# A change to a kernel

A Trainium2 kernel in Tile. Each change is traced through the code before it is run; then its result is given, and at the end why.

## The inputs

From the reference program:

~~~python
D_MODEL = 1024
BATCH = 1
SEQ = 512
DEPTH = 1
NSA_HEADS = 8
NSA_KV_GROUPS = 2
NSA_HEAD_DIM = 64
CMP_LEN = 32
CMP_STRIDE = 16
CMP_HIDDEN = 256
SEL_BLOCK = 64
SEL_TOPK = 16
WINDOW = 512
MLA_HEADS = 8
MLA_NOPE = 64
MLA_ROPE = 32
MLA_V = 64
MLA_Q_RANK = 384
MLA_KV_RANK = 256
ROPE_THETA = 10000.0
D_FF = 4 * D_MODEL
Q_BLOCK = 128
EPS = 1e-6
FORCE_BONUS = 1000.0
NSA_HG = NSA_HEADS // NSA_KV_GROUPS
NSA_Q_DIM = NSA_HEADS * NSA_HEAD_DIM
NSA_KV_DIM = NSA_KV_GROUPS * NSA_HEAD_DIM
IN_SPLITS = (NSA_Q_DIM, NSA_KV_DIM, NSA_KV_DIM, NSA_KV_DIM, NSA_KV_DIM, NSA_KV_DIM, NSA_KV_DIM,
             3 * NSA_HEADS, MLA_Q_RANK, MLA_KV_RANK, MLA_ROPE, D_MODEL, D_MODEL)
IN_DIM = sum(IN_SPLITS)
MIX_WIDTH = D_MODEL
M_HEADS = 4
M_HEAD_DIM = (MIX_WIDTH // 2) // M_HEADS
M_WIDTH = M_HEADS * M_HEAD_DIM
CONV_WIDTH = 4
CHUNK = 64
D_HEADS = 4
D_HEAD_DIM = (MIX_WIDTH // 2) // (2 * D_HEADS)
D_WIDTH = D_HEADS * 2 * D_HEAD_DIM
P_HEADS = 8
N_KEYS = 128
P_TOPK = 16
def setup_inputs(seed=0):
    out = dict(first_inputs(seed))
    for name, value in second_inputs(seed + 1).items():
        if name != "x":
            out[name + "_2"] = value
    return out
def setup_inputs(seed=0):
    import zlib
    import numpy as np
    out = dict(_drawn_inputs(seed))
    spreads = {}
    factors = {'b_ada': 3.286,
     'g_mix': 4.855,
     'pe_ck': 8.0,
     'w_ck1': 2.669,
     'pe_cv': 6.224,
     'g_cq': 8.0,
     'g_ckv': 8.0,
     'ada_b_2': 3.416,
     'norm1_g_2': 8.0,
     'conv_b_2': 25.184,
     'mlstm_norm_g_2': 8.0,
     'lambda_q1_2': 3.866,
     'lambda_k1_2': 3.61,
     'lambda_q2_2': 4.738,
     'lambda_k2_2': 4.072,
     'diff_norm_g_2': 8.0,
     'norm2_g_2': 8.0,
     'peer_w_query_2': 3.432,
     'peer_sub_keys_2': 3.425,
     'peer_u_2': 3.867,
     'peer_v_2': 3.453,
     'final_g_2': 8.416}
    for name, (base, spread) in spreads.items():
        noise = np.random.default_rng([zlib.crc32(name.encode()), seed]).standard_normal(out[name].shape)
        drawn = base * np.exp(spread * noise) if base else spread * noise
        out[name] = __import__('jax').numpy.asarray(drawn.astype(out[name].dtype))
    for name, factor in factors.items():
        out[name] = (out[name] * factor).astype(out[name].dtype)
    return out
~~~

## The kernel

This version passes the check below. Parts that the changes do not touch are left out, as marked.

~~~python
import math
from contextlib import ExitStack
import numpy as np
import concourse.bacc as bacc
import concourse.bass as bass
import concourse.tile as tile
from concourse import mybir
from concourse.bass_utils import run_bass_kernel_spmd
FT = mybir.dt.float32
FR = mybir.dt.float32r
BF = mybir.dt.bfloat16
I32 = mybir.dt.int32
U32 = mybir.dt.uint32
AF = mybir.ActivationFunctionType
OP = mybir.AluOpType
# ... lines 16 to 19 left out
D = 1024
KD = D // 128
NT = S // 128
# ... lines 23 to 34 left out
def host_constants():
# ... lines 36 to 39 left out
    kk = np.arange(512) - 384
# ... lines 41 to 48 left out
    c["qtab"] = np.concatenate([np.ones((64, S), f), cc, ss], 0).astype(f)
# ... lines 50 to 87 left out
V1 = [("b_ada", 48), ("c", 8), ("g_mix", 8), ("g_mlp", 8), ("g_final", 8), ("g_cq", 3), ("g_ckv", 2),
      ("pe_ck", 16), ("pe_cv", 16)]
V2 = [("ada_b_2", 48), ("c_2", 8), ("norm1_g_2", 8), ("norm2_g_2", 8), ("conv_w_2", 32), ("conv_b_2", 8), ("mlstm_norm_g_2", 4),
      ("diff_norm_g_2", 1)]
class K:
    def __init__(self, tc, A, offs, tap):
        self.tc, self.nc, self.A, self.offs, self.tap = tc, tc.nc, A, offs, tap
        self.es = ExitStack()
        self.n = 0
    def pool(self, name, bufs=1, side=None, space=None, es=None):
# ... lines 98 to 105 left out
    def base(self):
# ... lines 107 to 110 left out
        self.wraw = self.pool("wraw", 2, es=self.w_es)
        self.wsp = self.pool("wsp", 4, es=self.w_es)
        self.ada_es = ExitStack()
        self.adap = self.pool("ada", 1, es=self.ada_es)
        self.psum_es = None
        self.psum("ps1", mm=3, sc=2, tp=2, av=1)
# ... lines 117 to 119 left out
        self.ones = self.const.tile([128, 128], FT, name="ones")
        nc.gpsimd.memset(self.ones, 1.0)
        self.eps = self.const.tile([128, 1], FT, name="eps")
        nc.gpsimd.memset(self.eps, EPS)
# ... lines 124 to 128 left out
        self.ps = self.pool(name, 1, space=PSUM, es=self.psum_es)
        self.banks = banks
    def bank(self, tag="mm"):
        return self.ps.tile([128, 512], FT, name=tag, tag=tag, bufs=self.banks[tag])
# ... lines 133 to 136 left out
    def vecs(self, spec, name):
        nc = self.nc
        n = sum(k for _, k in spec)
        rows = self.wraw.tile([128, 8, 256], FT, name="wraw", tag="wraw").rearrange("p a b -> p (a b)")[:, :128]
        if n < 128:
            nc.gpsimd.memset(rows, 0.0)
        nc.scalar.dma_start(rows[:n, :], self.A[name])
        o, where = 0, {}
        for v, k in spec:
            where[v] = o
            o += k
        ps = self.bank("tp")
        nc.tensor.transpose(ps[:, :128], rows, self.ident)
        cols = self.const.tile([128, 128], FT, name=name + "c")
        nc.scalar.copy(cols, ps[:, :128])
        return {v: cols[:, where[v]:where[v] + k] for v, k in spec}
# ... lines 153 to 177 left out
        t = self.wraw.tile([128, 8, 256], FT, name="wraw", tag="wraw")
# ... lines 179 to 190 left out
    def projT(self, unit, rhs, tag="mm", order=None):
        ps = self.bank(tag)
# ... lines 193 to 198 left out
    def proj_fresh(self, units, rhs, order=FRESH, last=True, pss=None, fresh=False):
        fresh = fresh or pss is None
        pss = pss or [self.bank("mm") for _ in units]
        for k in order:
            for u, ps in zip(units, pss):
                self.mm3(ps[:u[0].shape[2], :], (u[0][:, k, :], u[1][:, k, :]), (rhs[0][:, k, :], rhs[1][:, k, :]),
                         fresh and k == order[0], last and k == order[-1])
        return pss
    def warm(self, func, after):
        self.nc.scalar.activation(self.junk1, after, func, scale=0.0)
    def ada(self, w, bias, ccol, mod, parts, pool=None, bufs=3):
        nc = self.nc
        pool = pool or self.adap
        for p in parts:
            acc = pool.tile([128, 512], FT, name="adacc", tag="adacc", bufs=1 if bufs < 4 else 2)
            for k in range(KD):
                t = pool.tile([128, 512], FT, name="adraw", tag="adraw", bufs=bufs)
                nc.sync.dma_start(t, w[k * 128:(k + 1) * 128, p * 512:(p + 1) * 512])
                if k == 0:
                    nc.vector.tensor_scalar(acc, t, ccol[:, 0:1], None, op0=OP.mult)
                else:
                    nc.vector.scalar_tensor_tensor(acc, t, ccol[:, k:k + 1], acc, op0=OP.mult, op1=OP.add)
                if k < KD - 1:
                    yield
            ps = self.bank("tp")
            for m in range(4):
                nc.tensor.transpose(ps[:, m * 128:(m + 1) * 128], acc[:, m * 128:(m + 1) * 128], self.ident)
            sl = slice(p * 4, p * 4 + 4)
            nc.vector.tensor_reduce(mod[:, sl], ps.rearrange("p (m n) -> p m n", m=4), AX, OP.add)
            nc.vector.tensor_tensor(mod[:, sl], mod[:, sl], bias[:, sl], OP.add)
            yield
    def run(self, gen, n=1):
        for _ in range(n):
            if next(gen, 0) == 0:
                return
    def acol(self, sc, g, name, ks=(0, KD)):
# ... lines 235 to 238 left out
    def square(self, x, pool, scale=None, tag="sq", bufs=2):
        sq = pool.tile([128, 512], FT, name="sq", tag=tag, bufs=bufs)[:, :x.shape[1]]
        kw = {} if scale is None else {"scale": scale}
        self.nc.scalar.activation(sq, x, AF.Square, **kw)
        return sq
    def sq_add(self, acc, x, pool, first, **kw):
        if first:
            s = kw.get("scale")
            self.nc.scalar.activation(acc, x, AF.Square, **({} if s is None else {"scale": s}))
            return
        sq = self.square(x, pool, **kw)
        self.nc.vector.tensor_tensor(acc, acc, sq, OP.add)
    def colsum(self, *accs, tag="sc", ts=(0, NT), n=128):
        nc = self.nc
        ps = self.bank(tag)
        for t in range(*ts):
            for i, acc in enumerate(accs):
                nc.tensor.matmul(ps[:, t * 128:t * 128 + n], acc[:, t * 128:(t + 1) * 128], self.ones[:, :n],
                                 start=i == 0, stop=i == len(accs) - 1)
        return ps.rearrange("p (t n) -> p t n", t=NT)[:, slice(*ts), 0]
    def rsq(self, s, n, pool, name):
        nc = self.nc
        r = pool.tile([128, s.shape[1]], FT, name=name)
        nc.scalar.activation(r, s, AF.Sqrt, bias=self.eps, scale=1.0 / n)
        nc.vector.reciprocal(r, r)
        return r
    def bcast(self, r, tag="sc"):
        ps = self.bank(tag)
        n = r.shape[1]
        for t in range(n):
            self.nc.tensor.matmul(ps[:, t * 128:(t + 1) * 128], r[:, t:t + 1].to_broadcast([128, 128]), self.ident,
                                  start=True, stop=True)
        return ps[:, :n * 128]
    def norm_mod(self, x, a, sh, rb, hT, pool, ts=(0, NT), ks=range(KD)):
        nc = self.nc
        sl = slice(ts[0] * 128, ts[1] * 128)
        n = sl.stop - sl.start
        for k in ks:
            t = pool.tile([128, n], FT, name="hn", tag="hn", bufs=3)
            nc.vector.scalar_tensor_tensor(t, x[:, k, sl], a[:, k:k + 1], rb, op0=OP.mult, op1=OP.mult)
            hi, lo = hT[0][:, k, sl], hT[1][:, k, sl]
            if k % 2 == 0:
                nc.scalar.activation(hi, t, AF.Identity, bias=sh[:, k:k + 1])
                nc.vector.scalar_tensor_tensor(lo, t, sh[:, k:k + 1], hi, op0=OP.add, op1=OP.subtract)
            else:
                h = pool.tile([128, n], FT, name="hf", tag="hf", bufs=2)
                nc.scalar.activation(h, t, AF.Identity, bias=sh[:, k:k + 1])
# ... lines 286 to 292 left out
    def turn(self, tail, rhs, evac, sums, root, norm, first, hT):
# ... lines 294 to 296 left out
        for i, u in tail:
            ps = self.bank("mm")
            self.part(ps, u, rhs, ks, sl[0], True, True)
            evac(i, ps, 0)
        for n, (i, u) in enumerate(tail):
            ps = self.bank("mm")
# ... lines 303 to 314 left out
        pss = [self.bank("mm" if n < 2 else "av") for n in range(len(first))]
        order = self.FRESH
        for n, k in enumerate(order):
            for u, ps in zip(units, pss):
# ... lines 319 to 325 left out
        for u, ps in zip(units[2:], pss[2:]):
            self.part(ps, u, hT, order, sl[0], True, True)
        for n, k in enumerate(order):
            for u, ps in zip(units, pss):
                self.part(ps, u, hT, [k], sl[1], n == 0, n == KD - 1)
        return pss
def softmax_head(kk, pool, q, k, rows, T, bias, scale, sums):
    nc = kk.nc
    n = (T + 1) * 128
    sc = kk.bank("sc")
    for i, (a, b) in enumerate(((0, 0), (0, 1), (1, 0))):
        nc.tensor.matmul(sc[:, :n], q[a][rows, T * 128:(T + 1) * 128], k[b][rows, :n], start=i == 0, stop=i == 2)
    P = pool.tile([128, S], FT, name="P", tag="P", bufs=PB)
    nm = pool.tile([128, 1], FT, name="nm", tag="nm", bufs=6)
    nc.vector.tensor_tensor_reduce(P[:, :n], sc[:, :n], bias[:, 384 - T * 128:512], -scale, 3e38,
                                   OP.add, OP.min, nm)
    nc.scalar.activation(P[:, :n], P[:, :n], AF.Exp, bias=nm, scale=-1.0, accum_out=sums)
    return P
def stack_q(nc, q, ps, rows, scale):
    other = slice(64 - rows.start, 128 - rows.start)
    nc.scalar.activation(q[rows, :], ps[rows, :], AF.Copy, scale=scale)
    nc.vector.scalar_tensor_tensor(q[other, :], ps[rows, :], scale, q[rows, :], op0=OP.mult, op1=OP.subtract)
def stack_k(nc, t, ps, rows):
    for o in (0, 64):
        nc.scalar.copy(t[0][o:o + 64, :], ps[rows, :])
    for o in (0, 64):
        nc.vector.tensor_tensor(t[1][o:o + 64, :], ps[rows, :], t[0][rows, :], OP.subtract)
def transposed(kk, pool, P, T, eng):
    nc = kk.nc
    n = (T + 1) * 128
    tp = kk.bank("tp")
    for b in range(T + 1):
        nc.tensor.transpose(tp[:, b * 128:(b + 1) * 128], P[:, b * 128:(b + 1) * 128], kk.ident)
    Pt = pool.tile([128, S], FT, name="Pt", tag="Pt", bufs=3)
    if eng == "act":
        nc.scalar.copy(Pt[:, :n], tp[:, :n])
    else:
        nc.vector.tensor_copy(Pt[:, :n], tp[:, :n])
    return Pt
def out_T(kk, o, oT, T, pool):
    nc = kk.nc
    tp = kk.bank("tp")
    for c in range(4):
        nc.tensor.transpose(tp[:, c * 128:(c + 1) * 128], o[:, c * 128:(c + 1) * 128], kk.ident)
    v = tp.rearrange("p (c n) -> p c n", c=4)
    kk.split_to(oT[0][:, :, T * 128:(T + 1) * 128], oT[1][:, :, T * 128:(T + 1) * 128], v)
def block1(kk, stop=None):
# ... lines 373 to 379 stand in the diff
        nc.sync.dma_start(t, A[which])
        return {n: t[:, o:o + w] for n, (o, w) in kk.offs[which].items()}
    h = kk.h = tuple(kk.hp.tile([128, KD, S], FR, name="h" + n) for n in "hl")
    win = A["w_in"]
    with ExitStack() as es:
        xp = kk.pool("xp", 1, es=es, side="right")
        xT = xp.tile([128, KD, S], FT, name="xT")
        man = tc.manual_schedule()
        man.__enter__()
# ... lines 389 to 399 stand in the diff
            if k % 2 == 0:
                raws["t"] = kk.wraw.tile([128, 8, 256], FT, name="wraw", tag="wraw")
            raws[k] = raws["t"].rearrange("p a b -> p (a b)")[:, k % 2 * 768:k % 2 * 768 + 768]
            nc.sync.dma_start(raws[k], wide[k * 128:k * 128 + 128, :])
        us = {}
        rest = [xp.tile([128, KD, 256], FR, name="rest" + n) for n in "hl"]
        def w_split(k):
            if k % 2 == 0:
                us["t"] = [kk.wsp.tile([128, 8, 128], FR, name="w" + n, tag="w" + n).rearrange("p a b -> p (a b)")
                           for n in "hl"]
            u = [t[:, k % 2 * 512:k % 2 * 512 + 512] for t in us["t"]]
            r = [t[:, k, :] for t in rest]
            nc.scalar.copy(u[0], raws[k][:, :512])
            nc.scalar.copy(r[0], raws[k][:, 512:])
            nc.gpsimd.tensor_tensor(u[1], raws[k][:, :512], u[0], OP.subtract)
# ... lines 415 to 503 stand in the diff
    npool = kk.pool("nsa", 1, es=np_es, side="right")
    cp_es = ExitStack()
    cp = kk.pool("cmp", 1, es=cp_es)
    xj = {}
    for i, nm in enumerate("kv"):
        x = xj[nm] = cp.tile([128, 16, 96], FT, name="xj" + nm)
        nc.gpsimd.memset(x, 0.0)
        for g in range(2):
            t = cp.tile([128, S], FT, name=f"kk{nm}{g}", tag="kk", bufs=2)
            nc.gpsimd.memset(t[64:128, S - 32:S], 0.0)
            nc.scalar.copy(t[0:64, :], pss[i][g * 64:g * 64 + 64, :])
            nc.vector.tensor_copy(t[64:128, 0:S - 1], pss[i][g * 64:g * 64 + 64, 1:S])
            v = t.rearrange("p (c j a) -> p j c a", j=8, a=2)
            for half in range(2):
                nc.vector.tensor_tensor(x[:, half * 8:half * 8 + 8, g * 32:g * 32 + 31], v[:, :, half:half + 31, 0],
                                        v1[f"pe_c{nm}"][:, half * 8:half * 8 + 8, None].to_broadcast([128, 8, 31]),
                                        OP.add)
    ada = kk.ada(A["w_ada"], v1["b_ada"], v1["c"], mod, range(4, 12))
    kz, vr = {}, {}
    for nm, c0 in (("s", 768), ("w", 1024)):
        kk.run(ada, 2)
        if nm == "w":
            C = consts(npool, "consts1")
        ps = pss[2 if nm == "s" else 4]
        for g in range(2):
            t = kz[nm, g] = [npool.tile([128, S], FR, name=f"k{n}{nm}{g}") for n in "hl"]
            stack_k(nc, t, ps, slice(g * 64, g * 64 + 64))
        ps = pss[3 if nm == "s" else 5]
        vt = npool.tile([128, S], FT, name="vt", tag="sneg", bufs=3)
        nc.scalar.copy(vt, ps)
        ps = kk.bank("tp")
        for t in range(NT):
            nc.tensor.transpose(ps[:, t * 128:(t + 1) * 128], vt[:, t * 128:(t + 1) * 128], kk.ident)
        v = npool.tile([128, NT, 128], FT, name="vr" + nm)
        nc.vector.tensor_copy(v, ps.rearrange("p (t n) -> p t n", t=NT))
        vr[nm] = v
    qp = {}
    for jj in range(2):
        t = kk.wraw.tile([128, 8, 256], FT, name="wraw", tag="wraw")
        v = t.rearrange("p k (g c) -> p k g c", g=2)
        for g in range(2):
            nc.sync.dma_start(v[:, :, g, :], win[:, g * 256 + jj * 128:g * 256 + jj * 128 + 128]
                              .rearrange("(k p) n -> p k n", p=128))
        for j2 in range(2):
# ... lines 548 to 551 left out
            for g in range(2):
                q = qp[g, j] = npool.tile([128, S], FR, name=f"q{g}{j}")
                rows = slice(g * 64, g * 64 + 64)
                stack_q(nc, q, ps, rows, C["qs"][rows, j:j + 1])
    C.update(consts(ao, "consts2"))
    raw = kk.wraw.tile([128, 8, 256], FT, name="wraw", tag="wraw")
# ... lines 558 to 563 left out
    ps = kk.projT(kk.wunit(raw[:, :, 0:128]), h)
# ... lines 565 to 568 left out
    pk = kk.bank("mm")
# ... lines 570 to 573 left out
    ps = kk.bank("tp")
# ... lines 575 to 580 left out
    for nm in "kv":
        w2 = cp.tile([128, 2, 64], FT, name="w2" + nm)
        nc.sync.dma_start(w2, A[f"w_c{nm}2"].rearrange("(j p) n -> p j n", p=128))
        hps = [kk.bank("mm") for _ in range(2)]
        for half in range(2):
            w1 = kk.wload(A[f"w_c{nm}1"], 0, 256, k0=half * 8)
            for j2 in range(8):
                j = half * 8 + j2
# ... lines 589 to 591 left out
        if nm == "k":
# ... lines 593 to 598 left out
            ps = kk.bank("mm")
# ... lines 600 to 604 left out
        else:
# ... lines 606 to 613 left out
            for g in range(2):
                ps = kk.bank("mm")
# ... lines 616 to 618 left out
                nc.vector.tensor_tensor(vcbd[g].rearrange("p (r n) -> p r n", r=4), ps[:, :256].rearrange("p (r n) -> p r n", r=4),
                                        C["bdv"][:, :, None].to_broadcast([128, 4, 64]), OP.mult)
# ... lines 621 to 623 left out
    def compressed(T):
        q0 = T * 128
        o = npool.tile([128, S], FT, name="o", tag="o", bufs=2)
        sc = kk.bank("mm")
# ... lines 628 to 636 left out
        nc.vector.tensor_tensor(c8, c8, C["cnd"][:, None, T * 32:(T + 1) * 32].to_broadcast([128, 8, 32]), OP.add)
        cf = cs.rearrange("p j g c -> p (j g c)")
        nc.vector.tensor_tensor(c8, c8, C["csl"][:, :, None].to_broadcast([128, 8, 32]), OP.mult)
# ... lines 640 to 642 left out
        nc.vector.tensor_tensor(c8, c8, mx[:, :, None].to_broadcast([128, 8, 32]), OP.subtract)
# ... lines 644 to 647 left out
        nc.vector.reciprocal(sm, sm)
# ... lines 649 to 651 left out
        nc.vector.tensor_tensor(cn.rearrange("p g j c -> p j g c"), cs,
                                sm.rearrange("p (j g) -> p j g", g=2)[:, :, :, None].to_broadcast([128, 4, 2, 32]),
                                OP.mult)
        cpt = npool.tile([128, 2, 128], FT, name="cpt", tag="cpt", bufs=1)
        tp = kk.bank("mm")
        for g in range(2):
            nc.tensor.transpose(tp[:, g * 128:(g + 1) * 128], cn[:, g].rearrange("p j c -> p (j c)"), kk.ident)
        nc.scalar.copy(cpt, tp[:, :256].rearrange("p (g n) -> p g n", g=2))
        av = kk.bank("mm")
        for g in range(2):
            nc.tensor.matmul(av[:, g * 256:(g + 1) * 256], cpt[:, g, :], vcbd[g], start=True, stop=True)
        nc.scalar.copy(o, av)
        return o
    gd = [kk.dram.tile([128, KD, S], FT, name=f"gd{i}") for i in range(2)]
    def branch_gates():
        for i in range(2):
            for c in range(0, D, 256):
                raw = kk.wload(win, 1976 + i * D + c, 256)
# ... lines 670 to 678 left out
    def branch(T, o, b, nm, g):
# ... lines 680 to 683 left out
        av = kk.bank("av")
        for h0 in range(0, 4, hb):
# ... lines 686 to 689 left out
            tp = kk.bank("tp")
# ... lines 691 to 694 left out
            for i, hh in enumerate(hs):
                sl = slice(i * n, (i + 1) * n)
                scale = slope[4 * g + hh]
                nm_ = npool.tile([128, 1], FT, name="nm", tag="nm", bufs=6)
                nc.vector.tensor_tensor_reduce(sneg[:, sl], sc[:, sl], C["negd"][:, 384 - q0:512], -scale, 3e38,
                                               OP.add, OP.min, nm_)
                nc.scalar.activation(P[:, sl], sneg[:, sl], AF.Exp, bias=nm_, scale=-1.0, accum_out=sums[:, hh:hh + 1])
            for i in range(hb * w):
                nc.tensor.transpose(tp[:, i * 128:(i + 1) * 128], P[:, i * 128:(i + 1) * 128], kk.ident)
            Pt = npool.tile([128, S], FT, name="Pt", tag="Pt", bufs=3)
            turn[0] += 1
            if turn[0] % 2:
                nc.scalar.copy(Pt[:, :hb * n], tp[:, :hb * n])
            else:
                nc.vector.tensor_copy(Pt[:, :hb * n], tp[:, :hb * n])
            for i, hh in enumerate(hs):
                for kb in range(w):
                    nc.tensor.matmul(av[:, hh * 128:(hh + 1) * 128], Pt[:, (i * w + kb) * 128:(i * w + kb + 1) * 128],
# ... lines 713 to 715 left out
        nc.vector.reciprocal(sg, sg)
        nc.vector.tensor_tensor(sg, sg, gate[:, T, b * 8 + g * 4:b * 8 + g * 4 + 4], OP.mult)
        tmp = npool.tile([128, 4, 64], FT, name="otmp", tag="otmp", bufs=2)
        nc.vector.tensor_tensor(tmp, av.rearrange("p (a n) -> p a n", a=4)[:, :, g * 64:g * 64 + 64],
                                sg[:, :, None].to_broadcast([128, 4, 64]), OP.mult)
# ... lines 721 to 737 left out
    with ExitStack() as es:
# ... lines 739 to 743 left out
        acc = [npool.tile([128, S], FT, name=f"lacc{i}", tag="Pt", bufs=3) for i in range(2)]
        rs = []
        for i in range(5):
# ... lines 747 to 752 left out
            kk.sq_add(acc[i // 3], zt[i], npool, i in (0, 3), tag="sneg", bufs=3)
            if i == 4:
                kk.run(gates, 1)
            if i in (3, 4):
                rs.append(kk.rsq(kk.colsum(acc[i - 3], tag="mm"), (384, 256)[i - 3], cp, f"rm{i}"))
        for a, (lo, hi, g) in enumerate(((0, 3, v1["g_cq"]), (3, 5, v1["g_ckv"]))):
            rb = kk.bcast(rs[a], "mm")
# ... lines 760 to 769 left out
        for t in range(NT):
            ps = kk.bank("mm")
# ... lines 772 to 790 left out
        ps = kk.projT(kk.wunit(e), (cT[0][:, 0:3, :], cT[1][:, 0:3, :]))
# ... lines 792 to 802 left out
    def mla_head(i, qm, km):
        sums = ap_.tile([128, NT], FT, name="sums", tag="sums", bufs=2)
        av = kk.bank("av")
        scale = 96 ** -0.5
        for Ts in ((3,), (0, 1), (2,)):
# ... lines 808 to 811 left out
            tp = kk.bank("tp")
            at, blocks = 0, []
            for T in Ts:
                n = (T + 1) * 128
                sl = slice(at, at + n)
                nc.tensor.matmul(sc[:, sl], qm[:, T * 128:(T + 1) * 128], km[:, :n], start=True, stop=True)
                nm = ap_.tile([128, 1], FT, name="nm", tag="nm", bufs=6)
                nc.vector.tensor_tensor_reduce(sneg[:, sl], sc[:, sl], cmask[:, 384 - T * 128:512], -scale, 3e38,
                                               OP.add, OP.min, nm)
                nc.scalar.activation(P[:, sl], sneg[:, sl], AF.Exp, bias=nm, scale=-1.0, accum_out=sums[:, T:T + 1])
                blocks += [(T, kb, at + kb * 128) for kb in range(T + 1)]
                at += n
            for T, kb, o_ in blocks:
                nc.tensor.transpose(tp[:, o_:o_ + 128], P[:, o_:o_ + 128], kk.ident)
            if len(Ts) == 2:
                nc.vector.tensor_copy(Pt[:, :at], tp[:, :at])
            else:
                nc.scalar.copy(Pt[:, :at], tp[:, :at])
            for T, kb, o_ in blocks:
                nc.tensor.matmul(av[:, T * 128:(T + 1) * 128], Pt[:, o_:o_ + 128],
                                 vm[:, kb, (i // 2) * 128:(i // 2) * 128 + 128], start=kb == 0, stop=kb == T)
        nc.vector.tensor_scalar(sums, sums, 1e-30, None, op0=OP.max)
        nc.vector.reciprocal(sums, sums)
        b = i % 2
        nc.vector.tensor_tensor(o[:, :, i * 64:i * 64 + 64],
                                av.rearrange("p (t n) -> p t n", t=NT)[:, :, b * 64:b * 64 + 64],
                                sums[:, :, None].to_broadcast([128, NT, 64]), OP.mult)
# ... lines 839 to 841 left out
    for i in range(8):
# ... lines 843 to 845 left out
        if i % 2:
            c = i // 2
            tp = kk.bank("tp")
            for T in range(NT):
                nc.tensor.transpose(tp[:, T * 128:(T + 1) * 128], o[:, T, c * 128:(c + 1) * 128], kk.ident)
            kk.split_to(omT[0][:, c, :], omT[1][:, c, :], tp)
# ... lines 852 to 858 left out
    with ExitStack() as es:
        y2 = kk.pool("y2", 1, es=es)
        for c in range(0, D, 256):
            raw = kk.wraw.tile([128, 8, 256], FT, name="wraw", tag="wraw")
# ... lines 863 to 881 left out
    kk.x_es = ExitStack()
    kk.xp = kk.pool("x1", 1, side="right", es=kk.x_es)
    x1 = kk.x1 = kk.xp.tile([128, KD, S], FT, name="x1")
    with ExitStack() as es:
        y2 = kk.pool("y3", 1, es=es)
        acc = y2.tile([128, S], FT, name="acc")
# ... lines 888 to 892 left out
        def evac(i, ps, half=None):
            sl = slice(0, S) if half is None else slice(half * 256, half * 256 + 256)
            nc.vector.scalar_tensor_tensor(x1[:, i, sl], ps[:, sl], mod[:, 16 + i:17 + i], xt[:, i, sl],
                                           op0=OP.mult, op1=OP.add)
            if i == WARM:
                kk.warm(AF.Sqrt, x1[:, i, 0:1])
            if i < KD - 1:
                kk.sq_add(acc[:, sl], x1[:, i, sl], y2, i == 0)
            else:
                nc.scalar.activation(sq[:, sl], x1[:, i, sl], AF.Square)
        sq = y2.tile([128, S], FT, name="sq7")
# ... lines 904 to 913 left out
        a = kk.acol(mod[:, 32:40], v1["g_mlp"], "a1")
        raws = [kk.wload(fc1, c, 256) for c in (0, 256)]
        first = [lambda i=i: kk.wunit(raws[i // 2][:, :, i % 2 * 128:i % 2 * 128 + 128], lo_eng=LO1[i]) for i in range(3)]
        kk.first = kk.turn(tail, yT, evac,
                           lambda hf: kk.colsum(acc, sq, ts=kk.HALVES[hf], n=64),
                           lambda hf, t: kk.rsq(t, D, y2, f"r{hf}"),
                           lambda hf, r: kk.norm_mod(x1, a, mod[:, 24:32], kk.bcast(r), h, y2, kk.HALVES[hf]),
# ... lines 921 to 923 left out
    v2 = kk.v2
    mod2 = kk.mod2 = kk.const.tile([128, 48], FT, name="mod2")
    win2 = A["w_in_2"]
    with ExitStack() as es:
        fp = kk.pool("mlp", 1, es=es)
        sc = fp.tile([128, KD], FT, name="siluc")
        nc.scalar.activation(sc, v2["c_2"], AF.Silu)
        ada = kk.ada(A["ada_w_2"], v2["ada_b_2"], sc, mod2, range(12))
        acc = [fp.tile([128, S], FT, name=f"acc{i}") for i in range(2)]
        sq = [fp.tile([128, S], FT, name=f"sq7{i}") for i in range(2)]
        tail = []
        def evac(i, ps, q, half=None):
            sl = slice(0, S) if half is None else slice(half * 256, half * 256 + 256)
            nc.vector.scalar_tensor_tensor(x1[:, i, sl], ps[:, sl], mod[:, 40 + i:41 + i], x1[:, i, sl],
                                           op0=OP.mult, op1=OP.add)
            if q == 3:
                for m, kw in enumerate(({}, {"scale": v1["g_final"][:, i:i + 1]})):
                    if i < KD - 1:
                        kk.sq_add(acc[m][:, sl], x1[:, i, sl], fp, i == 0, **kw)
                    else:
                        nc.scalar.activation(sq[m][:, sl], x1[:, i, sl], AF.Square, **kw)
        for q in range(4):
# ... lines 946 to 960 left out
            for c in range(0, D, 256):
# ... lines 962 to 970 left out
        raw = kk.wraw.tile([128, 8, 256], FT, name="wraw", tag="wraw")
# ... lines 972 to 983 left out
        a = kk.acol(mod2[:, 8:16], v2["norm1_g_2"], "a2")
        nc.vector.tensor_tensor(a, a, v1["g_final"], OP.mult)
        r0 = fp.tile([128, NT], FT, name="r0")
        def root(hf, s):
            r = kk.rsq(s[0], D, fp, f"r0{hf}")
# ... lines 989 to 992 left out
            r1 = kk.rsq(t, D, fp, f"r1{hf}")
            nc.vector.tensor_tensor(r1, r1, r, OP.mult)
            return r1
        kk.first = kk.turn(tail, r, lambda i, ps, hf: evac(i, ps, 3, hf),
                           lambda hf: [kk.colsum(acc[m], sq[m], ts=kk.HALVES[hf], n=64) for m in range(2)],
                           root,
                           lambda hf, r: kk.norm_mod(x1, a, mod2[:, 0:8], kk.bcast(r, "tp"), h, fp, kk.HALVES[hf]),
                           [gate_unit, unit(2056, LO2[0]), unit(2568, LO2[1])], h)
        kk.taps("x2T", x1)
        rb = kk.bcast(r0, "tp")
        for i in range(KD):
            nc.vector.scalar_tensor_tensor(x1[:, i, :], x1[:, i, :], v1["g_final"][:, i:i + 1], rb,
# ... lines 1005 to 1007 left out
def block2(kk):
    nc, A = kk.nc, kk.A
    h, x1, v2 = kk.h, kk.x1, kk.v2
    win = A["w_in_2"]
    mod = kk.mod2
# ... lines 1013 to 1021 left out
    nc.scalar.dma_start(lv, A["lambdas"][None, :].to_broadcast([128, 256]).rearrange("p (a n) -> p a n", a=4))
# ... lines 1023 to 1026 left out
    ps = kk.first.pop(0)
    g4 = lambda name: ge.tile([4, S], FT, name=name)
    ig, xf, lf, F, bl = g4("ig"), g4("xf"), g4("lf"), g4("F"), g4("bl")
    nc.scalar.activation(ig, ps[0:4, :], AF.Identity, bias=gb[:, 0:1])
    nc.scalar.activation(xf, ps[32:36, :], AF.Identity, bias=gb[:, 1:2])
    nc.scalar.activation(lf, xf, AF.Abs)
    nc.scalar.activation(lf, lf, AF.Exp, scale=-1.0)
    nc.scalar.activation(lf, lf, AF.Ln, bias=1.0)
# ... lines 1035 to 1041 left out
    for T in range(NT):
        sl = slice(T * 128, T * 128 + 128)
        last = slice(T * 128 + 127, T * 128 + 128)
        nc.vector.tensor_tensor_scan(F[:, sl], kk.ones[0:4, :], lf[:, sl], 0.0, OP.mult, OP.add)
# ... lines 1046 to 1054 left out
    nc.scalar.activation(em, em, AF.Exp, scale=-1.0)
    def gate_columns():
        ps = kk.bank("tp")
# ... lines 1058 to 1076 left out
        return kk.projT(kk.wunit(kk.wload(win, c0, 128), lo_eng="pool" if made[0] <= EARLY else "dve"), h)
    def two(name, shape, dtype=FT):
        return pb.tile(shape, dtype, name=name, tag=name, bufs=2)
    def rows(ps, dst):
        vt = pb.tile([128, S], FT, name="vt", tag="vt", bufs=3)
        nc.scalar.copy(vt, ps)
        tp = kk.bank("tp")
        for t in range(NT):
            nc.tensor.transpose(tp[:, t * 128:(t + 1) * 128], vt[:, t * 128:(t + 1) * 128], kk.ident)
        nc.vector.tensor_copy(dst, tp.rearrange("p (t n) -> p t n", t=NT))
    def diff_proj(i, q, kz, v):
# ... lines 1088 to 1092 left out
        rows(proj(3080 + i * 128), v)
        yield
    def conv(c0, i, t):
        ps = proj(c0)
# ... lines 1097 to 1100 left out
        cw = v2["conv_w_2"]
        nc.vector.tensor_scalar(y, u[:, 3:], cw[:, 24 + i:25 + i], v2["conv_b_2"][:, i:i + 1], op0=OP.mult, op1=OP.add)
# ... lines 1103 to 1105 left out
    def mlstm_proj(i, q, k, v, sg):
# ... lines 1107 to 1111 left out
        rows(proj(1024 + i * 128), v[:, :, 0:128])
# ... lines 1113 to 1115 left out
    def head_norms(i, od, hm, sg):
        ss = pb.tile([128, 2, NT], FT, name="hss", tag="hss", bufs=2)
        junk = pb.tile([128, 128], FT, name="junk", tag="junk", bufs=1)
        for a, o in enumerate((od, hm)):
            for T in range(NT):
                nc.scalar.activation(junk, o[:, T, :], AF.Square, accum_out=ss[:, a, T:T + 1])
        nc.scalar.activation(ss, ss, AF.Sqrt, bias=kk.eps, scale=1.0 / 128)
        nc.vector.reciprocal(ss, ss)
        for a, o in enumerate((od, hm)):
            nc.vector.tensor_tensor(o, o, ss[:, a, :, None].to_broadcast([128, NT, 128]), OP.mult)
            tp = kk.bank("tp")
            for T in range(NT):
                nc.tensor.transpose(tp[:, T * 128:(T + 1) * 128], o[:, T, :], kk.ident)
            if a == 0:
                nc.vector.tensor_scalar(f[4 + i], tp, v2["diff_norm_g_2"], 1.0 - (0.8 - 0.6), op0=OP.mult, op1=OP.mult)
            else:
                nc.vector.scalar_tensor_tensor(f[i], tp, v2["mlstm_norm_g_2"][:, i:i + 1], sg, op0=OP.mult, op1=OP.mult)
            yield
    def mlstm(hd, q, k, v, hm):
        cb = kk.bank("sc")
        nc.tensor.matmul(cb, kk.ident[:, hd:hd + 1].to_broadcast([128, 128]), cmz, start=True, stop=True)
        cd = ma.tile([128, NT, 128], FT, name="cd", tag="cd", bufs=1)
        nc.vector.tensor_tensor(cd, cb.rearrange("p (t n) -> p t n", t=NT),
                                C["tdiag"][:, None, :].to_broadcast([128, NT, 128]), OP.add)
# ... lines 1140 to 1142 left out
        for j in range(NT):
            n = S - j * 128
            W = ma.tile([128, S], FT, name="W", tag="W", bufs=2)
            for T in range(j, NT):
                i = pairs.index((j, T))
                src = cd[:, T, :] if T == j else cc[:, T * 128:(T + 1) * 128]
                nc.scalar.activation(W[:, T * 128:(T + 1) * 128], src, AF.Exp, bias=gc[:, i * 4 + hd:i * 4 + hd + 1],
                                     scale=-1.0)
# ... lines 1151 to 1156 left out
        for T2 in range(2):
            av = kk.bank("tp")[:, :260].rearrange("p (t n) -> p t n", t=2)
            for t in range(2):
                T = T2 * 2 + t
                for j in range(T + 1):
                    nc.tensor.matmul(av[:, t, :], Ps[j][:, T * 128:(T + 1) * 128], v[:, j, :],
                                     start=j == 0, stop=j == T)
            den = ma.tile([128, 2], FT, name="den", tag="den", bufs=2)
            nc.vector.tensor_copy(den, av[:, :, 128])
# ... lines 1166 to 1168 left out
            nc.vector.reciprocal(d2, d2)
            nc.vector.tensor_tensor(hm[:, T2 * 2:T2 * 2 + 2, :], av[:, :, 0:128],
                                    d2[:, :, None].to_broadcast([128, 2, 128]), OP.mult)
            yield
    def diff(q, kz, v, od):
        av = kk.bank("av")
        sms = pb.tile([128, NT, 2], FT, name="dsm", tag="dsm", bufs=2)
        for T in (3, 0, 2, 1):
# ... lines 1177 to 1180 left out
            nc.vector.reciprocal(sm[:, 1:2], sm[:, 1:2])
# ... lines 1182 to 1185 left out
            for kb in range(T + 1):
                nc.tensor.matmul(av[:, T * 128:(T + 1) * 128], Pt[:, kb * 128:(kb + 1) * 128], v[:, kb, :],
                                 start=kb == 0, stop=kb == T)
            yield
        nc.vector.reciprocal(sms[:, :, 0:1], sms[:, :, 0:1])
# ... lines 1191 to 1218 left out
    with ExitStack() as es:
        np_ = kk.pool("n3", 1, es=es)
        acc = np_.tile([128, S], FT, name="acc")
        sq = np_.tile([128, S], FT, name="sq7")
        def evac(i, ps, half=None):
# ... lines 1224 to 1234 left out
        kk.xrd = kk.dram.tile([128, KD, S], FT, name="xrd")
        pss = kk.proj_fresh(first, h, order)
# ... lines 1237 to 1250 left out
        kk.qraw = [kk.wload(A["peer_w_query_2"], c * 256, 256) for c in range(2)]
        first = [lambda i=i: kk.wunit(kk.qraw[i // 2][:, :, i % 2 * 128:i % 2 * 128 + 128], lo_eng=LO3[i]) for i in range(2)]
        kk.first = kk.turn(tail, h, evac,
                           lambda hf: kk.colsum(acc, sq, ts=kk.HALVES[hf], n=64),
                           lambda hf, t: kk.rsq(t, D, np_, f"r{hf}"),
                           lambda hf, r: kk.norm_mod(x1, a, mod[:, 24:32], kk.bcast(r), h, np_, kk.HALVES[hf]),
                           first, h)
# ... lines 1258 to 1266 left out
    def add(self, eng, cost, fn, deps=(), aim=0.0, nbytes=0, ring=(), after=(), lat=0.0):
        o = Op()
        o.eng, o.cost, o.fn, o.aim, o.nbytes, o.lat = eng, cost, fn, aim, nbytes, lat
        o.deps, o.after, o.n = [d for d in deps if d is not None], list(after), len(self.ops)
# ... lines 1271 to 1294 left out
        for _ in self.ops:
# ... lines 1296 to 1316 left out
ND = NT - NG
NPRE = 64
LEAD, EACH, TOTAL = 36.0, 100, 310
# ... lines 1320 to 1328 left out
def peer(kk, out):
    nc, A, h = kk.nc, kk.A, kk.h
    mod = kk.mod2
# ... lines 1332 to 1379 left out
    with ExitStack() as es:
        qp = kk.pool("query", 1, es=es)
        pss = kk.first
# ... lines 1383 to 1422 left out
    late, uraw, us, gas, vraw, vs, gts, ws = {}, {}, {}, {}, {}, {}, {}, {}
# ... lines 1424 to 1508 left out
    bufs = {"ur": 3, "u": 2, "mm": 3, "ga": 4, "sc": 2, "oh": OHB, "stg": 2}
# ... lines 1510 to 1550 left out
    def route(T, aim, span, start):
# ... lines 1552 to 1597 left out
        def rows():
# ... lines 1599 to 1718 left out
    at = LEAD - EACH
# ... lines 1720 to 1740 left out
    accs = [[kk.ps.tile([128, 512], FT, name=f"acc{t}{q}") for q in range(2)] for t in range(ND)]
# ... lines 1742 to 1764 left out
    def gains():
        for q in range(2):
            ps = kk.bank("mm")
            for k in range(4):
                nc.tensor.matmul(ps[:, k * 128:(k + 1) * 128],
                                 mod[:, 40 + q * 4 + k:41 + q * 4 + k].to_broadcast([128, 128]),
                                 kk.ident, start=True, stop=True)
            nc.scalar.copy(g2[:, halves[q]], ps)
# ... lines 1773 to 1780 left out
    def residual(t):
        src = [gacc[t][:, sl] for sl in halves] if t < NG else accs[t - NG]
        y = fp.tile([128, D], FT, name="fy", tag="fy", bufs=2)
        sq = fp.tile([128, D], FT, name="fsq", tag="fsq", bufs=1)
# ... lines 1785 to 1789 left out
        nc.scalar.activation(sq, xr[t], AF.Square, accum_out=ss)
# ... lines 1791 to 1818 left out
        ps = None
# ... lines 1820 to 1883 left out
    A = {n: nc.dram_tensor(f"in_{n}", a.shape, mybir.dt.from_np(a.dtype), kind="ExternalInput").ap()
         for n, a in arrays.items()}
    out = nc.dram_tensor("out", (S, D), FT, kind="ExternalOutput").ap()
    with tile.TileContext(nc) as tc:
        kk = K(tc, A, offs, {})
# ... lines 1889 to 1895 left out
~~~

## The check

Each version is built for the chip and then run in the instruction-level simulator with its race detector on. The run must end, and the outputs must be finite and agree with the reference within bounds. A version can fail by a data race, a semaphore race, a deadlock, NaN or inf, wrong values, a read of memory that it has not written, or a refusal by the build. The simulator fills memory that was never written with NaN and refuses most reads of bytes that still belong to an earlier tile. Tile gives a tile its slot at its first write; tiles of one tag take their slots in the order in which the code first writes them, while other ready work may be reordered; a deadlock over slots is found when the kernel is built.

## Change 1, to the kernel above

~~~diff
--- before.py
+++ after.py
@@ -373,7 +373,6 @@
     nc, A, tc = kk.nc, kk.A, kk.tc
     ph = ExitStack()
     v1 = kk.vecs(V1, "v1")
-    kk.v2 = kk.vecs(V2, "v2")
     mod = kk.const.tile([128, 48], FT, name="mod1")
     def consts(pool, which):
         t = pool.tile(list(A[which].shape), FT, name=which)
@@ -389,11 +388,14 @@
         for k in range(0, KD, 2):
             nc.sync.dma_start(xT[:, k:k + 2, :], A["x_t"][:, k:k + 2, :])
         wide = win[:, 512:1280]
-        def ada_load(k):
-            t = xp.tile([128, KD, 2, 128], FT, name="adraw", tag="adraw", bufs=4)
-            for i in range(2):
-                nc.sync.dma_start(t[:, :, i, :], A["w_ada"][:, i * D + k * 128:i * D + k * 128 + 128]
-                                  .rearrange("(r p) n -> p r n", p=128))
+        NPE = 2
+        def ada_load(p):
+            t = xp.tile([128, KD, 2, 256], FT, name="adraw", tag="adraw", bufs=3)
+            for half in range(2):
+                for i in range(2):
+                    nc.sync.dma_start(t[:, half * 4:half * 4 + 4, i, :],
+                                      A["w_ada"][half * 512:half * 512 + 512, i * D + p * 256:i * D + p * 256 + 256]
+                                      .rearrange("(r p) n -> p r n", p=128))
             return t
         raws = {}
         def w_load(k):
@@ -415,89 +417,101 @@
             nc.gpsimd.tensor_tensor(r[1], raws[k][:, 512:], r[0], OP.subtract)
             us[k] = [[t[:, i * 128:i * 128 + 128] for t in u] for i in range(4)]
             us[k] += [[t[:, i * 128:i * 128 + 128] for t in r] for i in range(2)]
-        sqs = [xp.tile([128, KD, 2, 128], FT, name="adraw", tag="adraw", bufs=4).rearrange("p a b c -> p (a b c)")
-               for _ in range(2)]
-        ads = {}
+        sqs = xp.tile([128, KD, 2, 256], FT, name="adraw", tag="adraw", bufs=3).rearrange("p a b c -> p (a b c)")
+        ads = {0: ada_load(0)}
         w_load(0)
-        ads[0] = ada_load(0)
         w_load(1)
         ads[1] = ada_load(1)
-        sq = [sqs[i // 2][:, i % 2 * 1024:i % 2 * 1024 + 1024] for i in range(4)]
+        w_load(2)
+        w_load(3)
+        sq = [sqs[:, i * 1024:i * 1024 + 1024] for i in range(4)]
+        c64 = xp.tile([128, NPE, 64], FT, name="c64")
+        nc.vector.tensor_copy(c64, v1["c"][:, :NPE, None].to_broadcast([128, NPE, 64]))
         for i in range(4):
-            v = xT[:, 2 * i:2 * i + 2, :].rearrange("p a n -> p (a n)")
-            if i < 2:
-                nc.scalar.activation(sq[i], v, AF.Square)
-            else:
-                nc.vector.tensor_tensor(sq[i], v, v, OP.mult)
-        nc.vector.tensor_tensor(sq[2], sq[2], sq[3], OP.add)
-        w_split(0)
+            nc.scalar.activation(sq[i], xT[:, 2 * i:2 * i + 2, :].rearrange("p a n -> p (a n)"), AF.Square)
+            if i:
+                nc.vector.tensor_tensor(sq[0], sq[0], sq[i], OP.add)
         kk.warm(AF.Sqrt, kk.eps)
-        pss = [kk.bank(t) for t in ("mm", "mm", "mm", "av", "sc", "sc")]
-        r = xp.tile([128, NT], FT, name="r1")
-        for i in range(3):
-            for t in range(NT):
-                for a in range(2):
-                    o = a * 512 + t * 128
-                    nc.tensor.matmul(pss[t][:, :64], sq[i][:, o:o + 128], kk.ones[:, :64],
-                                     start=i == 0 and a == 0, stop=i == 2 and a == 1)
-        for t in range(NT):
-            nc.scalar.activation(r[:, t:t + 1], pss[t][:, :1], AF.Sqrt, bias=kk.eps, scale=1.0 / D)
-        accs, ps = {}, None
-        def ada_sum(k):
-            acc = accs[k] = xp.tile([128, 2, 128], FT, name="adacc", tag="adacc", bufs=2)
-            for r_ in range(KD):
+        s = kk.colsum(sq[0][:, :512], sq[0][:, 512:], tag="tp", n=64)
+        accs = {}
+        def ada_sum(p, rows):
+            for r_ in rows:
                 c = v1["c"][:, r_:r_ + 1]
-                if r_ == 0:
-                    nc.vector.tensor_scalar(acc, ads[k][:, r_], c, None, op0=OP.mult)
+                if p not in accs:
+                    accs[p] = xp.tile([128, 2, 256], FT, name="adacc", tag="adacc", bufs=2)
+                    nc.vector.tensor_scalar(accs[p], ads[p][:, r_], c, None, op0=OP.mult)
                 else:
-                    nc.vector.scalar_tensor_tensor(acc, ads[k][:, r_], c, acc, op0=OP.mult, op1=OP.add)
-        def ada_col(k):
-            for i in range(2):
-                o = k % 4 * 128 + i * 64
-                nc.tensor.matmul(ps[:, o:o + 64], accs[k][:, i, :], kk.ones[:, :64], start=True, stop=True)
+                    nc.vector.scalar_tensor_tensor(accs[p], ads[p][:, r_], c, accs[p], op0=OP.mult, op1=OP.add)
+        def area(p, i):
+            return ps[:, p % 2 * 256 + i * 64:p % 2 * 256 + i * 64 + 64]
+        def ada_col(p):
+            for i in range(4):
+                nc.tensor.matmul(area(p, i), accs[p][:, i // 2, i % 2 * 128:i % 2 * 128 + 128], kk.ones[:, :64],
+                                 start=True, stop=True)
         a = kk.const.tile([128, KD], FT, name="a0")
         two = [t[:, :16].rearrange("p (a b) -> p a b", a=2) for t in (mod, v1["b_ada"])]
-        def gains(k):
-            o = k % 4 * 128
-            nc.vector.tensor_tensor(two[0][:, :, k], ps[:, o:o + 128].rearrange("p (a b) -> p a b", a=2)[:, :, 0],
-                                    two[1][:, :, k], OP.add)
-            nc.vector.scalar_tensor_tensor(a[:, k:k + 1], mod[:, 8 + k:9 + k], 1.0, v1["g_mix"][:, k:k + 1],
-                                           op0=OP.add, op1=OP.mult)
+        def add_up(to, p, at, b):
+            v = ps[:, at * 256:at * 256 + 256].rearrange("p (a j n) -> p a j n", a=2, j=2)[:, :, :, 0]
+            nc.vector.tensor_tensor(to[:, :, 2 * p:2 * p + 2], v, b[:, :, 2 * p:2 * p + 2], OP.add)
+        def gains(p):
+            add_up(two[0], p, p % 2, two[1] if p else two[0])
+            nc.vector.scalar_tensor_tensor(a[:, 2 * p:2 * p + 2], mod[:, 8 + 2 * p:10 + 2 * p], 1.0,
+                                           v1["g_mix"][:, 2 * p:2 * p + 2], op0=OP.add, op1=OP.mult)
         ts = {}
         def scaled(k):
-            ts[k] = xp.tile([128, 512], FT, name="hn", tag="hn", bufs=3)
+            ts[k] = kk.adap.tile([128, 512], FT, name="adraw", tag="adraw", bufs=3)
             nc.vector.scalar_tensor_tensor(ts[k], xT[:, k, :], a[:, k:k + 1], rb, op0=OP.mult, op1=OP.mult)
             nc.scalar.activation(h[0][:, k, :], ts[k], AF.Identity, bias=mod[:, k:k + 1])
         def low(k):
             nc.vector.scalar_tensor_tensor(h[1][:, k, :], ts[k], mod[:, k:k + 1], h[0][:, k, :],
                                            op0=OP.add, op1=OP.subtract)
-        def project(k):
-            terms = [(0, 0), (1, 0), (0, 1)]
+        pss = [kk.bank(t) for t in ("mm", "mm", "mm", "av", "sc", "sc")]
+        def project(k, terms):
             units = list(range(6))
             for c, i in [(c, i) for c in terms for i in units] if k < KD - 1 else [(c, i) for i in units for c in terms]:
-                nc.tensor.matmul(pss[i], us[k][i][c[0]], h[c[1]][:, k, :], start=k == 0 and c == terms[0],
-                                 stop=k == KD - 1 and c == terms[-1])
-        ada_sum(0)
-        nc.vector.reciprocal(r, r)
+                nc.tensor.matmul(pss[i], us[k][i][c[0]], h[c[1]][:, k, :], start=k == 0 and c == (0, 0),
+                                 stop=k == KD - 1 and c == (0, 1))
+        ada_sum(0, range(NPE, 5))
+        r = kk.rsq(s, D, xp, "r1")
+        w_split(0)
+        ps = kk.bank("tp")
+        for i in range(4):
+            for r_ in range(NPE):
+                nc.tensor.matmul(area(1, i), ads[0][:, r_, i // 2, i % 2 * 128:i % 2 * 128 + 128], c64[:, r_, :],
+                                 start=r_ == 0, stop=r_ == NPE - 1)
         rb = kk.bcast(r, "tp")
-        ps = kk.bank("tp")
+        ada_sum(0, range(5, KD))
+        w_split(1)
+        add_up(two[0], 0, 1, two[1])
         ada_col(0)
         gains(0)
-        scaled(0)
-        for k in range(KD):
-            if k + 2 < KD:
-                w_load(k + 2)
-                ads[k + 2] = ada_load(k + 2)
-            if k + 1 < KD:
-                w_split(k + 1)
-                ada_sum(k + 1)
-                ada_col(k + 1)
+        for p in range(4):
+            k = 2 * p
+            if p < 2:
+                ads[p + 2] = ada_load(p + 2)
+                w_load(k + 4)
+                w_load(k + 5)
+            scaled(k)
+            scaled(k + 1)
+            if p < 3:
+                w_split(k + 2)
+                w_split(k + 3)
+                ada_sum(p + 1, range(1))
             low(k)
-            if k + 1 < KD:
-                gains(k + 1)
-                scaled(k + 1)
-            project(k)
+            if p < 3:
+                ada_sum(p + 1, range(1, 2))
+            low(k + 1)
+            project(k, [(0, 0), (1, 0), (0, 1)])
+            if p < 3:
+                ada_sum(p + 1, range(2, KD))
+                project(k + 1, [(0, 0), (1, 0)])
+                ada_col(p + 1)
+                project(k + 1, [(0, 1)])
+                gains(p + 1)
+            else:
+                project(k + 1, [(0, 0), (1, 0), (0, 1)])
         man.__exit__(None, None, None)
+    kk.v2 = kk.vecs(V2, "v2")
     ao = kk.pool("ao", 1, es=ph)
     onT = tuple(ao.tile([128, 4, S], FR, name="on" + n) for n in "hl")
     np_es = ExitStack()
~~~

### Trace

1. The hunks, in order.
- Hunk 1: `kk.v2 = kk.vecs(V2, "v2")` leaves the head of `block1`. It uses one `wraw` tile, one `tp` bank and a const tile.
- Hunk 2: `ada_load(p)` loads `[128, 8, 2, 256]` tiles, tag `adraw` of `xp`, bufs 3, four DMAs each; `NPE = 2`.
- Hunk 3: one `sqs` tile. The preload order becomes `ada_load(0)`, `w_load(0)`, `w_load(1)`, `ada_load(1)`, `w_load(2)`, `w_load(3)`. New `c64`. The square sum goes through `colsum` on `tp`. `ada_sum`, `ada_col` and `gains` work per pair `p` in one `tp` bank `ps`. `ts` moves to `kk.adap` tag `adraw`. The main loop has four trips. `vecs(V2)` follows the manual block.

2. `vecs(V2)`. The printed reads of `kk.v2` start at `v2 = kk.v2` in the MLP part, after the new place. It is traced after the manual block and writes its own `rows`, bank and `cols`. No reader comes earlier.

3. SBUF space. `adraw` in `xp` goes from 4 × 8 KiB = 32 KiB to 3 × 16 KiB = 48 KiB. `adacc` goes from 2 × 1 KiB to 2 × 2 KiB, `c64` adds 512 B, and `hn` (3 × 2 KiB) leaves `xp`. The net growth is about 12.5 KiB. `ts` in `kk.adap` has the shape and bufs (`[128, 512]`, 3) that `ada` uses for that tag. The other live pools are partly left out, so the total cannot be formed.

4. `wraw` slots (pool `wraw`, 2 bufs). `w_load` takes a tile on even `k`: R0 (k=0,1), R1 (2,3), R2 (4,5), R3 (6,7). `v1`'s `rows` frees after its transpose.
- R0 and R1 are loaded up front.
- Trip p=0: `w_load(4)` needs R0's slot, whose readers `w_split(0)` and `w_split(1)` are traced before the loop.
- Trip p=1: `w_load(6)` needs R1, read by `w_split(2)` and `w_split(3)` in trip 0.

Each release is traced before the write that needs it.

5. `wsp` slots (4 bufs per tag `wh`, `wl`). Even `k` gives four tiles per tag, at k=0,2,4,6, which equals 4. `rest[:, k, :]` is written per `k` before `project(k)`.

6. `adraw` slots in `xp` (bufs 3). The tiles are `sqs`, `ads[0..3]`. The first writes in code order are `ads[0]`, `ads[1]`, then `sqs` by the `Square`, which fills three slots.
- `ads[2]` (trip 0) needs `sqs` or `ads[0]` free. `sqs` ends at `colsum`, and `ads[0]` ends at `ada_sum(0, range(5, KD))` and the `area(1, i)` matmuls. All come before the loop, and none waits on a DMA queued behind `ads[2]`.
- `ads[3]` (trip 1) needs a second free slot. Both of those are free by then, and `ads[1]` ends in trip 0 at `ada_sum(1, range(2, KD))`.

No cycle forms here.

7. `tp` banks (2). The order of `bank()` calls and first writes is `s`, `ps`, `rb`.
- `s` is read by `rsq`'s `Sqrt`, traced before `ps`.
- `ps` takes the other bank.
- `rb` needs the bank of `s`, and `bcast` depends on `r` anyway.

`ps` and `rb` then live through the loop, with no third `tp` tile until `vecs(V2)`. `pss` takes 3 + 1 + 2 = 6 banks, for 8 in all.

8. Square sum. `sq[0]` gathers `sq[1..3]`, each 1024 wide (two `k` chunks). `colsum` adds both 512 halves per token tile, with `start=i == 0`, into columns `t*128 .. t*128+64`. Each group closes before the next opens, and `[:, t, 0]` reads written columns. All eight chunks are counted, and `rsq` scales by `1/D`.

9. Pair 0, split sum. Does the PE part plus the DVE part cover rows 0..7 exactly once?
- `area(1, i)` is columns 256 + 64i. It accumulates `ads[0][:, r_, i // 2, ...]` against `c64[:, r_, :]` for r_=0,1. `c64` is written by `tensor_copy` beforehand.
- `ada_sum(0, ...)` covers rows 2..4 and then 5..7. The first row uses `tensor_scalar`, since `0 not in accs`.

The Trainium skill, "PSUM — Partial Sum Buffer", says a first matmul clears the written-bits of the whole bank but not the data. Group i finishes both matmuls before group i+1 starts, so no open group is lost.

`add_up(two[0], 0, 1, two[1])` reads columns 256, 320, 384, 448 as (a, j) with i = 2a + j. It writes `mod` columns 0, 1, 8, 9 with the bias. `ada_col(0)` writes columns 0..255. `gains(0)` adds them onto `two[0]`, so the bias enters once. Each `tensor_tensor` has one PSUM input.

10. Pairs 1..3. `ada_load(p)` puts row `r*128 + partition` at `t[:, r]`, because half 1 starts at row 512 = 4 × 128. Columns are `i*D + p*256`, which are chunks 2p and 2p+1 of shift and scale.
- Rows: `range(1)`, `range(1, 2)`, `range(2, KD)` cover 0..7.
- `ada_col(1)` overwrites columns 256..511 after `add_up` read them; the tile history orders that.
- `ada_col(2)` reuses 0..255 after `gains(0)`, and `ada_col(3)` reuses 256..511 after `gains(1)`.
- The same skill page warns that PE and DVE on one bank collide even at disjoint columns. Tile serializes same-bank pairs within the one tensor `ps`, and every DVE read of `ps` is also followed only by PE writes that depend on later DVE work: `ada_col(p+1)` reads `accs[p+1]`, finished after `gains(p)`. One pair remains, `add_up` against `ada_col(0)`. It rests on that bank serialization, the same reliance as `ada_col(k+1)` after `gains(k)`.
- `adacc` bufs 2: `accs[2]` needs `accs[0]`, freed at `ada_col(0)`; `accs[3]` needs `accs[1]`, freed in trip 0.

11. `ts` slots (3). Trip 0 writes `ts[0]` and `ts[1]`, and both `low` calls end them in the same trip. Trip 1 writes `ts[2]` and `ts[3]`, the latter in the slot of `ts[0]`. At most two are live. `scaled(2p)` reads `a[:, 2p]` and `mod[:, 2p]`, written by `gains(p)` in the previous trip, or before the loop for p=0.

12. `project` flags. `start` is set only for k=0 with term (0,0), the first write of each `pss[i]`. `stop` falls at k=7 with (0,1), the last term in the unit-major order of trip 3. For k=1,3,5 the terms are split 2 + 1 around `ada_col`, which starts groups in a different bank. All three terms are issued for every k, after `low(k)`.

13. Engine queues in trip 0. ACT runs `scaled` and then the copies of `w_split(2)` and `w_split(3)`, which need loads issued before the loop. PE's `ada_col(1)` waits on DVE's `ada_sum(1)`, which needs only `ads[1]`. In trip 1, `w_split(4)` needs `w_load(4)`, queued on sync behind `ads[2]`, whose slot frees before the loop. Lines 107 to 110 and the internals of `manual_schedule` are left out.

14. Weighing. Slot counts, PSUM groups, row coverage and bias handling all close on printed lines. The open items are the 12.5 KiB of SBUF growth, which could bring a build refusal, and the bank pair `add_up(two[0], 0, 1, two[1])` / `ada_col(0)`. The riskiest new access is that reuse of `ps`, closed by both using the one tile from `ps = kk.bank("tp")`. The version is expected to pass.

Verdict before the run: it passes the check (chance of passing: 77 in 100).

### Result

The version passed the check.

## Why change 1 passed

A near version deadlocked:

~~~text
DeadlockException: Deadlock detected!
Tile wraw_130 (needed by I-131, InstMemset from kernel.py::142) is waiting for a slot of tag 'wraw' (without tag= or offset=, a tile's tag is its name) of pool 'wraw' (bufs=2); all of that tag's slots are held by wraw_110, wraw_118.
Tile adraw_195 (needed by I-196, InstDMACopy from kernel.py::396) is waiting for a slot of tag 'adraw' (without tag= or offset=, a tile's tag is its name) of pool 'xp' (bufs=3); all of that tag's slots are held by adraw_104, adraw_105, adraw_113.
If the tiles on a line above must be live at the same time, raise bufs= for their tag or give some of them another tag.
  line 1901, in kernel: with tile.TileContext(nc) as tc:
~~~

From that version to this one:

~~~diff
--- before.py
+++ after.py
@@ -432,5 +432,4 @@
             if i:
                 nc.vector.tensor_tensor(sq[0], sq[0], sq[i], OP.add)
-        kk.v2 = kk.vecs(V2, "v2")
         kk.warm(AF.Sqrt, kk.eps)
         s = kk.colsum(sq[0][:, :512], sq[0][:, 512:], tag="tp", n=64)
@@ -513,4 +512,5 @@
                 project(k + 1, [(0, 0), (1, 0), (0, 1)])
         man.__exit__(None, None, None)
+    kk.v2 = kk.vecs(V2, "v2")
     ao = kk.pool("ao", 1, es=ph)
     onT = tuple(ao.tile([128, 4, S], FR, name="on" + n) for n in "hl")
~~~

The fragile point is the tag `wraw` (2 bufs). `vecs` takes its `rows` tile from it, and `nc.gpsimd.memset(rows, 0.0)` is that tile's first write.

In the near version `kk.v2 = kk.vecs(V2, "v2")` stood inside the manual block, after `w_load(0)` to `w_load(3)`. Those loads had filled both slots, which the message names `wraw_110` and `wraw_118`. The memset `I-131` waits for one of them.

Those tiles are released only by `w_split`, whose `nc.gpsimd.tensor_tensor` calls are traced later on the same GpSimd queue. Likely they sit behind the blocked memset, so neither can go on; the message does not name that pair.

The `adraw` line likely follows from it. The copy and transpose of `vecs` stand on ScalarE and TensorE before `colsum` and the `area(1, i)` matmuls, so `sqs` and `ads[0]` are never released and `ada_load(2)` finds all three slots held.

The rule behind the message: inside a manually scheduled block, a tile waits for ever when its tag's slots are held by tiles that can only be freed by instructions queued behind the tile's own first write. The passing version calls `vecs(V2)` after `man.__exit__`, when every `w_split` is already traced. Inside the block, each of the four `wraw` tiles follows the release it needs. Tile found the deadlock while building, so no program existed.

On a chip. No chip run of this version is shown, and a pass in the simulator leaves that open.

The trace in hindsight. Steps 2 and 4 decided it: `vecs(V2)` follows the manual block, and each `wraw` release is traced before the write needing it. Step 2 did not test the `wraw` slot of `rows` itself, where the near version broke.

Step 10 holds in its count of pairs: each `gains(p)` with p < 3 is followed by `ada_col(p + 1)`, which waits on the later `ada_sum(p + 1)`, and only `add_up` against `ada_col(0)` remains. It is false in "the same reliance as `ada_col(k+1)` after `gains(k)`": in the earlier code `ada_col(k + 1)` read `accs[k + 1]`, which VectorE wrote after `gains(k)`, so that pair did not rest on bank serialization alone.



The pass settles the 12.5 KiB growth and, for the simulator only, the pair `add_up` / `ada_col(0)`. Steps 3 and 13 rested on left-out lines.

To carry over. When a helper call that takes a tile of a shared tag is moved into or around a manually scheduled block, count that tag's live slots at the new place. Check that the instructions that free them are not traced after the helper's first write on the same engine.
